# A change to a kernel

A Trainium2 kernel in raw Bass. Each change is traced through the code before it is run; then its result is given, and at the end why.

## The inputs

From the reference program:

~~~python
D_MODEL = 1024
BATCH = 1
SEQ = 256
DEPTH = 1
GRID_W = 64
N_DIFF_HEADS = 4
DIFF_HEAD_DIM = 64
DIFF_V_DIM = 2 * DIFF_HEAD_DIM
ROPE_THETA = 500000.0
ROPE_DIM = DIFF_HEAD_DIM // 4
Q_BLOCK = 128
N_NA_HEADS = 8
NA_HEAD_DIM = 64
NA_KR_MAX = 8
NA_KC = 16
A_QK_W = N_DIFF_HEADS * 2 * DIFF_HEAD_DIM
A_V_W = N_DIFF_HEADS * DIFF_V_DIM
B_W = N_NA_HEADS * NA_HEAD_DIM
IN_W = 2 * A_QK_W + A_V_W + 3 * B_W + 2 * D_MODEL
PEER_HEADS = 8
PEER_N_KEYS = 128
PEER_N_EXPERTS = PEER_N_KEYS * PEER_N_KEYS
PEER_QUERY_DIM = 256
PEER_TOPK = 16
PEER_TOKEN_BLOCK = 128
EPS = 1e-6
kernel_name = "hybrid_diffattn_natten_peer_block"
_drawn_inputs = setup_inputs
def setup_inputs(seed: int = 0) -> dict:
    key = jax.random.key(seed)
    ks = jax.random.split(key, 20)
    f32 = jnp.float32
    nrm = lambda k, shape, scale: jax.random.normal(k, shape, f32) * scale
    return {
        "x": nrm(ks[0], (BATCH, SEQ, D_MODEL), 1.0),
        "w_in": nrm(ks[1], (DEPTH, D_MODEL, IN_W), D_MODEL ** -0.5),
        "w_proj_a": nrm(ks[2], (DEPTH, A_V_W, D_MODEL), A_V_W ** -0.5),
        "w_proj_b": nrm(ks[3], (DEPTH, B_W, D_MODEL), B_W ** -0.5),
        "w_out": nrm(ks[4], (DEPTH, D_MODEL, D_MODEL), D_MODEL ** -0.5),
        "norm_mix": 1.0 + nrm(ks[5], (DEPTH, D_MODEL), 0.02),
        "norm_ffn": 1.0 + nrm(ks[6], (DEPTH, D_MODEL), 0.02),
        "norm_final": 1.0 + nrm(ks[7], (D_MODEL,), 0.02),
        "lambda_q1": nrm(ks[8], (DEPTH, DIFF_HEAD_DIM), 0.1),
        "lambda_k1": nrm(ks[9], (DEPTH, DIFF_HEAD_DIM), 0.1),
        "lambda_q2": nrm(ks[10], (DEPTH, DIFF_HEAD_DIM), 0.1),
        "lambda_k2": nrm(ks[11], (DEPTH, DIFF_HEAD_DIM), 0.1),
        "diff_subln": 1.0 + nrm(ks[12], (DEPTH, DIFF_V_DIM), 0.02),
        "na_rpb": nrm(ks[13], (DEPTH, N_NA_HEADS, 2 * NA_KR_MAX - 1, 2 * NA_KC - 1), 0.1),
        "peer_w_query": nrm(ks[14], (DEPTH, D_MODEL, PEER_HEADS * PEER_QUERY_DIM), D_MODEL ** -0.5),
        "peer_sub_keys": nrm(ks[15], (DEPTH, PEER_HEADS, 2, PEER_N_KEYS, PEER_QUERY_DIM // 2), (PEER_QUERY_DIM // 2) ** -0.5),
        "peer_u": nrm(ks[16], (DEPTH, PEER_N_EXPERTS, D_MODEL), D_MODEL ** -0.5),
        "peer_v": nrm(ks[17], (DEPTH, PEER_N_EXPERTS, D_MODEL), 0.5),
    }
def setup_inputs(seed=0):
    import zlib
    import numpy as np
    out = dict(_drawn_inputs(seed))
    spreads = {}
    factors = {'norm_final': 2.866, 'lambda_k1': 4.413, 'lambda_q2': 4.713}
    for name, (base, spread) in spreads.items():
        noise = np.random.default_rng([zlib.crc32(name.encode()), seed]).standard_normal(out[name].shape)
        drawn = base * np.exp(spread * noise) if base else spread * noise
        out[name] = __import__('jax').numpy.asarray(drawn.astype(out[name].dtype))
    for name, factor in factors.items():
        out[name] = (out[name] * factor).astype(out[name].dtype)
    return out
~~~

## The kernel

This version passes the check below. Parts that the changes do not touch are left out, as marked.

~~~python
from contextlib import ExitStack
import numpy as np
import concourse.bass as bass
from concourse import mybir
F32 = mybir.dt.float32
F32R = mybir.dt.float32r
BF16 = mybir.dt.bfloat16
U32 = mybir.dt.uint32
ALU = mybir.AluOpType
ACT = mybir.ActivationFunctionType
AX_X = mybir.AxisListType.X
P = 128
T = 256
TB = T // P
D = 1024
C = D // P
DH = 64
HA = 4
HB = 8
GRID_W, KC, KR_MAX = 64, 16, 8
ROWS = T // GRID_W
PH, NK, TOPK = 8, 128, 16
HP = PH * 2
EPS = 1e-6
LAM_INIT = 0.8 - 0.6 * float(np.exp(-0.0))
SCALE = DH ** -0.5
SINK = -3.0e38
MASKED = -1.0e30
T_QA, T_KA, T_VA = 0, HA, 2 * HA
T_QB = 3 * HA
T_KB, T_VB = T_QB + 4, T_QB + 8
T_GATE = T_QB + 12
T_PROJ = T_GATE + 16
T_OUT = T_PROJ + C
T_QUERY = T_OUT + C
T_U = T_QUERY + HP
NE_TILES = NK
T_V = T_U + NE_TILES
T_END = T_V + NE_TILES
RAW = 4
RING = 4
# ... lines 42 to 49 stand in the diff
    CONST[_name] = (_at, _at + _n)
    _at += _n
N_CONST = _at
def unit_slot(n):
# ... lines 54 to 59 stand in the diff
    return dve(t), len(same)
def build(nc, stream, vrows, const, cols, keys, bias, lamv, gfin, h1_dram, a_dram, out):
    with ExitStack() as top:
        def psum(name, shape):
            return top.enter_context(nc.psum_tensor(name, shape, F32))
        def sem(name):
            return top.enter_context(nc.semaphore(name))
# ... lines 67 to 74 stand in the diff
            xT = sbs(front, "xT", [P, C, T])
            rstd = sbs(front, "rstd", [P, T])
            with ExitStack() as mixer:
                qkT = sbs(mixer, "qkT", [P, 16, T])
                gates = sbs(mixer, "gates", [P, 16, T])
                vtok = sbs(mixer, "vtok", [P, TB, 8, P])
                biasm = sbs(mixer, "biasm", [P, TB, HB, T])
# ... lines 82 to 94 left out
            with ExitStack() as router:
# ... lines 96 to 109 left out
                eq = sbs(router, "eq", [P, PH * TOPK, TOPK])
# ... lines 111 to 123 stand in the diff
        with ExitStack() as uphase:
            xhi = sbs(uphase, "xhi", [P, C, T], F32R)
            xlo = sbs(uphase, "xlo", [P, C, T], F32R)
            routeT = sbs(uphase, "routeT", [P, 3, T])
# ... lines 128 to 141 stand in the diff
        pO = [psum("pO0", [P, 512]), psum("pO1", [P, 512])]
        pSS = psum("pSS", [P, 2, 512])
        pS = [pSS[:, 0, :], pSS[:, 1, :]]
        pT = [psum("pT0", [P, 512]), psum("pT1", [P, 512])]
# ... lines 146 to 152 stand in the diff
        lo_ready = sem("lo_ready")
        tile_done = sem("tile_done")
        evac_act = sem("evac_act")
        evac_dve = sem("evac_dve")
        dve_order = sem("dve_order")
        act_order = sem("act_order")
        squares = sem("squares")
        ssq_done = sem("ssq_done")
        meansq = sem("meansq")
        root = sem("root")
        normed = sem("normed")
        norm_hi = sem("norm_hi")
        norm_lo = sem("norm_lo")
# ... lines 166 to 170 left out
        bias_masked = sem("bias_masked")
# ... lines 172 to 192 left out
        h1_stored = sem("h1_stored")
        key_scores = sem("key_scores")
        sbank_taken = sem("sbank_taken")
        pick_max = sem("pick_max")
        pick_exp = sem("pick_exp")
# ... lines 198 to 200 left out
        onehot_ready = sem("onehot_ready")
        g_done = sem("g_done")
        gelu_done = sem("gelu_done")
        a_stored = [sem(f"a_stored{s}") for s in range(2)]
        a_landed = [sem(f"a_landed{s}") for s in range(4)]
        final_landed = sem("final_landed")
# ... lines 207 to 214 stand in the diff
        out_stored = sem("out_stored")
        block = top.enter_context(nc.Block())
# ... lines 217 to 239 stand in the diff
                    load(g * RAW + s, s, stream[bass.ds(g * RAW + s, 1)])
            sp.wait_ge(h1_taken, 4)
            sp.dma_start(h1_dram, h1tok[:]).then_inc(h1_stored, 16)
            with sp.Fori(T_U // RAW, T_V // RAW) as g:
                for s in range(RAW):
# ... lines 245 to 277 stand in the diff
                act.wait_ge(raw_landed[s], turn * 16)
                if isinstance(t, int) and t < RING:
# ... lines 280 to 312 stand in the diff
                    act.wait_ge(max_ready, n + 1)
# ... lines 314 to 325 left out
                if k in (T_GATE, T_GATE + 1, T_PROJ - 3, T_PROJ - 2):
                    j = {T_GATE: 0, T_GATE + 1: 1, T_PROJ - 3: 2, T_PROJ - 2: 3}[k]
                    act.wait_ge(y_full, j + 1)
                    half, b = j // 2, j % 2
                    act.activation(yhi[:, half * HA:(half + 1) * HA, b * P:(b + 1) * P], yf[:], ACT.Copy).then_inc(y_hi, 1)
            for k in range(T_PROJ, T_QUERY):
                hi_at(k + LEAD)
                if k < T_OUT:
# ... lines 334 to 349 stand in the diff
                if turns is not None:
                    act.wait_ge(a_stored[s2], turns)
                act.activation(ast[s2][:], pO[s2][:, 0:T], ACT.Gelu).then_inc(evac_act, 1)
            def store(i, s2, count):
                act.wait_ge(evac_act, count)
                act.dma_start(a_dram[bass.ds(i, 1)] if not isinstance(i, int) else a_dram[i], ast[s2][:]).then_inc(a_stored[s2], 16)
            base = evac_engine(T_U - 1)[1]
            for i in range(8):
                hi_at(T_U + i + LEAD)
                n = i
                act.wait_ge(key_scores, n + 1)
                b, q4 = n // 4, n % 4
# ... lines 362 to 391 stand in the diff
                act.activation(ghi[s % 2][:], wfull[s % 2][:], ACT.Copy).then_inc(ghi_ready, 1)
# ... lines 393 to 404 stand in the diff
            def link(ins):
                order[0] += 1
                ins.then_inc(dve_order, 1)
                dve.wait_ge(dve_order, order[0])
            def norm(k, gain0, full):
                dve.wait_ge(ssq_done, k)
# ... lines 411 to 426 stand in the diff
            dve.wait_ge(lam_exps, 1)
# ... lines 428 to 435 stand in the diff
                dve.wait_ge(probs_turned, n + 1)
# ... lines 437 to 462 left out
            for k in range(T_PROJ + 1):
# ... lines 464 to 467 left out
                    link(dve.tensor_tensor(rtmp[:, 0, :], qkT[:, k, :], K("cos"), ALU.mult))
                    dve.wait_ge(rot_done, k + 1)
                    link(dve.tensor_tensor(rtmp[:, 1, :], pM[k % 2][:, 0:T], K("sin"), ALU.mult))
# ... lines 471 to 485 left out
                for n in units_at(k, 0):
                    dve.wait_ge(scores_done, n + 1)
                    if n < UNITS_A:
                        link(dve.tensor_reduce(mx[:, n, :], pSS[:, :, 0:T], AX_X, ALU.max))
                        dve.tensor_scalar(nmx[:, n, :], mx[:, n, :], -SCALE, None, ALU.mult).then_inc(max_ready, 1)
# ... lines 491 to 497 stand in the diff
                                                 biasm[:, b, 2 * h:2 * h + 2, :], ALU.mult, ALU.add).then_inc(scores_taken, 1)
                        dve.wait_ge(scores_taken, n - UNITS_A + 1)
                        link(dve.tensor_reduce(mx[:, n, :], prob[:, n % 2, :, :], AX_X, ALU.max))
                        dve.tensor_scalar(nmx[:, n, :], mx[:, n, :], -1.0, None, ALU.mult).then_inc(max_ready, 1)
# ... lines 502 to 519 left out
            for k in range(T_PROJ, T_OUT):
# ... lines 521 to 530 left out
                dve.tensor_tensor(mlo[:, j, :], mfull[:, j % 2, :], mhi[:, j, :].bitcast(F32), ALU.subtract).then_inc(m_lo, 1)
                dve.wait_ge(m_lo, j + 1)
            for k in range(T_OUT, T_QUERY):
                j = k - T_OUT
                dve.wait_ge(tile_done, k + 1)
# ... lines 536 to 542 stand in the diff
                dve.tensor_copy(h1tok[:, b, q * 512:(q + 1) * 512], pT[j % 2][:]).then_inc(h1_taken, 1)
            def top16(vals, idx, src, work):
                link(dve.max(vals[:, 0:8], src))
                dve.max_index(idx[:, 0:8], vals[:, 0:8], src)
                link(dve.match_replace(work, vals[:, 0:8], src, SINK))
# ... lines 548 to 583 left out
            def one_hots(k, s):
                def row(a):
                    return routeT[:, a, bass.ds(k * GTOK, GTOK)].unsqueeze(2).to_broadcast([P, GTOK, P])
                io = iota[:].unsqueeze(1).to_broadcast([P, GTOK, P])
                dve.tensor_tensor(onehot[s][:, 1], row(1), io, ALU.is_equal).then_inc(dve_order, 1)
                dve.tensor_tensor(onehot[s][:, 0], row(0), io, ALU.is_equal).then_inc(dve_order, 1)
                dve.wait_ge(dve_order, k * 2 + (order[0] + 2))
# ... lines 591 to 607 stand in the diff
                dve.tensor_tensor(wfull[s % 2][:], aring[s][:], G[:, i, :] if isinstance(i, int) else G[:, bass.ds(i, 1), :], ALU.mult).then_inc(w_ready, 1)
            def low(i, s):
# ... lines 610 to 668 stand in the diff
                    pe.wait_ge(roped, k - 1)
                pe.matmul(pM[k % 2][:, 0:T], K("rot"), qkT[:, k, :], start=True, stop=True).then_inc(rot_done, 1)
# ... lines 671 to 724 left out
            def turn_y(j):
# ... lines 726 to 732 left out
                src = oA if half == 0 else oB
                last = None
# ... lines 735 to 751 stand in the diff
                    scores(n)
# ... lines 753 to 762 left out
            for k in range(T_PROJ, T_OUT):
                tile_wait(k)
                s = k % RING
                for half in range(2):
                    last = split_product(pO[k % 2][:, half * T:(half + 1) * T],
                                         [(whi[s][:, c, :], wlo[s][:, c, :], yhi[:, c, :], ylo[:, c, :]) for c in range(half * HA, (half + 1) * HA)])
                last.then_inc(tile_done, 1)
            pe.wait_ge(m_hi, C)
            pe.wait_ge(m_lo, C)
# ... lines 772 to 778 stand in the diff
                    pe.wait_ge(h1_taken, j - 1)
# ... lines 780 to 790 stand in the diff
            for i in range(8):
                b, q4 = i // 4, i % 4
                if i >= 2:
                    pe.wait_ge(sbank_taken, i - 1)
# ... lines 795 to 801 left out
            def u_tiles(start, stop, with_g):
                with pe.Fori(start // RING, stop // RING) as g:
                    for s in range(RING):
                        i = g * RING + s
                        pe.wait_ge(lo_ready, i + (T_U + 1))
# ... lines 807 to 814 stand in the diff
                            last.then_inc(g_done, 1)
            def turn_route(b):
                pe.wait_ge(routed, b + 1)
# ... lines 818 to 849 stand in the diff
        c[:, CONST[name][0]:CONST[name][1]] = a
    put("ident", np.eye(P, dtype=np.float32))
    put("iota", np.arange(P, dtype=np.float32)[None, :])
    put("ones", 1.0)
    put("iota16", np.arange(16, dtype=np.float32)[None, :])
    rope = DH // 4
    half = rope // 2
    inv = (np.float32(500000.0) ** (-np.arange(0, rope, 2, dtype=np.float32) / np.float32(rope))).astype(np.float32)
    ang = (np.arange(T, dtype=np.float32)[:, None] * inv[None, :]).astype(np.float32)
    rot = np.zeros((P, P), np.float32)
    cos = np.ones((P, T), np.float32)
    sin = np.zeros((P, T), np.float32)
# ... lines 862 to 884 left out
    stream = np.concatenate([tiles(np.asarray(w_in)[0]), tiles(w_proj), tiles(np.asarray(w_out)[0]),
                             tiles(np.asarray(peer_w_query)[0]), tiles(np.asarray(peer_u)[0].T)], axis=0)
    vrows = np.asarray(peer_v)[0].reshape(NE_TILES, P, C, P)
    xT = np.asarray(x)[0].T.reshape(C, P, T).transpose(1, 0, 2)
    cols = np.concatenate([np.asarray(norm_mix)[0].reshape(C, P).T, np.asarray(norm_ffn)[0].reshape(C, P).T,
                           np.asarray(diff_subln)[0].reshape(P, 1)], axis=1)
    keys = np.asarray(peer_sub_keys)[0].reshape(HP, NK, P).transpose(2, 0, 1)
    tok = np.arange(T)
    dr = tok[None, :] // GRID_W - tok[:, None] // GRID_W + KR_MAX - 1
    dc = np.clip(tok[None, :] % GRID_W - tok[:, None] % GRID_W + KC - 1, 0, 2 * KC - 2)
    bias = np.asarray(na_rpb)[0][:, dr, dc].reshape(HB, TB, P, T).transpose(2, 1, 0, 3)
# ... lines 896 to 904 left out
    a_dram = nc.dram_tensor("a_scratch", (NE_TILES, P, T), F32).ap()
# ... lines 906 to 911 left out
~~~

## The check

Each version is built for the chip and then run in the instruction-level simulator with its race detector on. The run must end, and the outputs must be finite and agree with the reference within bounds. A version can fail by a data race, a semaphore race, a deadlock, NaN or inf, wrong values, a read of memory that it has not written, or a refusal by the build. The simulator fills memory that was never written with NaN and refuses most reads of bytes that still belong to an earlier tile. The race detector takes semaphore waits and drains, with what follows from them, as order. Queue order serves between TensorE's matmuls and transposes, except in the row-tile case below; on another engine it does not order a compute instruction's write after an earlier compute instruction's read, whatever the distance. It also counts as data races, when nothing orders them, two engines on one PSUM bank and 32-partition quadrant, reads included; two matmuls from different row tiles of one tiling mode into one bank and quadrant; and two Pool instructions in which different Q7 cores both read or both write the same 16 partitions, the cores being counted from each operand's start partition. A wait on an engine's compute instruction covers its earlier compute instructions. Most reads of SBUF or PSUM bytes last written under another tensor's name are refused, padding included.

## Change 1, to the kernel above

~~~diff
--- before.py
+++ after.py
@@ -42,8 +42,10 @@
 LEAD = 3
 UNITS_A, UNITS_B = 8, 8
 SLOT_A, SLOT_B = T_QB, T_GATE
-U_PLAIN = NE_TILES // 2
-GTOK = T // (NE_TILES - U_PLAIN)
+G_FIRST = 60
+GTOK = 4
+G_STEPS = T // GTOK
+G_END = G_FIRST + G_STEPS
 CONST = {}
 _at = 0
 for _name, _n in (("ident", P), ("iota", P), ("rot", P), ("ones", P), ("cos", T), ("sin", T), ("iota16", 16), ("mask", GRID_W)):
@@ -54,6 +56,12 @@
     return SLOT_A + n if n < UNITS_A else SLOT_B + n - UNITS_A
 def units_at(slot, lag):
     return [n for n in range(UNITS_A + UNITS_B) if unit_slot(n) + lag == slot]
+def token_pair(t):
+    return T_VA <= t < T_QB or T_VB <= t < T_GATE
+def bank_of(t):
+    return (t // 2) % 2 if token_pair(t) else t % 2
+def last_use(t):
+    return max((x for x in range(t) if bank_of(x) == bank_of(t)), default=None)
 def evac_engine(t):
     dve = lambda x: x < T_VA or T_PROJ <= x < T_QUERY
     same = [x for x in range(t + 1) if dve(x) == dve(t)]
@@ -67,8 +75,10 @@
         def sbs(stack, name, shape, dt=F32):
             return stack.enter_context(nc.sbuf_tensor(name, shape, dt))
         raw = [sbs(top, f"raw{s}", [P, C, P]) for s in range(RAW)]
-        whi = [sbs(top, f"whi{s}", [P, C, P], F32R) for s in range(RING)]
-        wlo = [sbs(top, f"wlo{s}", [P, C, P], F32R) for s in range(RING)]
+        whis = sbs(top, "whis", [P, RING, C, P], F32R)
+        wlos = sbs(top, "wlos", [P, RING, C, P], F32R)
+        whi = [whis[:, s] for s in range(RING)]
+        wlo = [wlos[:, s] for s in range(RING)]
         with ExitStack() as front:
             cst = sbs(front, "cst", [P, N_CONST])
             col = sbs(front, "col", [P, 2 * C + 1])
@@ -111,13 +121,14 @@
                 route = sbs(router, "route", [P, TB, 3, PH, TOPK])
                 gsum = sbs(router, "gsum", [P, 2, PH])
                 h1tok = sbs(router, "h1tok", [P, TB, D])
-            small = sbs(front, "small", [P, 1])
+            ones = sbs(front, "ones", [P, P])
         G = sbs(top, "G", [P, NK, T])
         mx = sbs(top, "mx", [P, 16, 2])
         nmx = sbs(top, "nmx", [P, 16, 2])
         zs = sbs(top, "zs", [P, 16, 2])
         rz = sbs(top, "rz", [P, 16, 2])
         lam = sbs(top, "lam", [P, 8])
+        fin = sbs(top, "fin", [P, 8])
         ssA = sbs(top, "ssA", [P, 2, TB * HA])
         ident = sbs(top, "ident", [P, P])
         iota = sbs(top, "iota", [P, P])
@@ -128,14 +139,14 @@
             onehot = [sbs(uphase, f"onehot{s}", [P, 2, GTOK, P]) for s in range(2)]
             ast = [sbs(uphase, f"ast{s}", [P, T]) for s in range(2)]
         with ExitStack() as vphase:
+            htok = sbs(vphase, "htok", [P, TB, D])
+            gf = sbs(vphase, "gf", [P, D])
+            fsq = sbs(vphase, "fsq", [P, D])
+            glo = [sbs(vphase, f"glo{s}", [P, T], F32R) for s in range(2)]
+            vpad = sbs(vphase, "vpad", [P, T])
             aring = [sbs(vphase, f"aring{s}", [P, T]) for s in range(4)]
             wfull = [sbs(vphase, f"wfull{s}", [P, T]) for s in range(2)]
             ghi = [sbs(vphase, f"ghi{s}", [P, T], F32R) for s in range(2)]
-            glo = [sbs(vphase, f"glo{s}", [P, T], F32R) for s in range(2)]
-            zero = sbs(vphase, "zero", [P, 512], BF16)
-            gf = sbs(vphase, "gf", [P, D])
-            htok = sbs(vphase, "htok", [P, TB, D])
-            fin = sbs(vphase, "fin", [P, 8])
         def K(name):
             a, b = CONST[name]
             return cst[:, a:b]
@@ -146,7 +157,11 @@
         pM = [psum("pM0", [P, 512]), psum("pM1", [P, 512])]
         acc = [[pT[0], pT[1]], [pM[0], pM[1]]]
         raw_landed = [sem(f"raw_landed{s}") for s in range(RAW)]
+        x_landed = [sem("x_landed0"), sem("x_landed1")]
+        gains_landed = sem("gains_landed")
         const_landed = sem("const_landed")
+        ones_ready = sem("ones_ready")
+        squares_dve = sem("squares_dve")
         bias_landed = sem("bias_landed")
         keys_landed = sem("keys_landed")
         hi_ready = sem("hi_ready")
@@ -207,8 +222,10 @@
         w_ready = sem("w_ready")
         ghi_ready = sem("ghi_ready")
         glo_ready = sem("glo_ready")
-        zeroed = sem("zeroed")
+        vlo_ready = sem("vlo_ready")
         acc_done = sem("acc_done")
+        h2_ready = sem("h2_ready")
+        fin_sum = sem("fin_sum")
         fin_ms = sem("fin_ms")
         fin_root = sem("fin_root")
         out_ready = sem("out_ready")
@@ -217,23 +234,28 @@
         ngroups = (T_V - RAW) // RAW
         @block.sync
         def _(sp):
-            sp.dma_start(xT[:], const["xT"]).then_inc(const_landed, 16)
+            half = C // 2
+            for q in range(2):
+                sp.dma_start(xT[:, q * half:(q + 1) * half, :], const["xT"][:, q * half:(q + 1) * half, :]).then_inc(x_landed[q], 16)
+            sp.dma_start(raw[0][:], stream[0]).then_inc(raw_landed[0], 16)
+            sp.dma_start(col[:], cols).then_inc(gains_landed, 16)
+            for t in range(1, RAW):
+                sp.dma_start(raw[t][:], stream[t]).then_inc(raw_landed[t], 16)
             sp.dma_start(cst[:], const["cst"]).then_inc(const_landed, 16)
-            sp.dma_start(ident[:], const["cst"][:, 0:P]).then_inc(const_landed, 16)
-            sp.dma_start(iota[:], const["cst"][:, P:2 * P]).then_inc(const_landed, 16)
-            sp.dma_start(col[:], cols).then_inc(const_landed, 16)
+            sp.dma_start(ident[:], const["cst"][:, CONST["ident"][0]:CONST["ident"][1]]).then_inc(const_landed, 16)
+            sp.dma_start(iota[:], const["cst"][:, CONST["iota"][0]:CONST["iota"][1]]).then_inc(const_landed, 16)
             for s in range(4):
                 sp.dma_start(rtmp[:, s // 2, (s % 2) * DH:(s % 2 + 1) * DH], lamv[s:s + 1, :].to_broadcast([P, DH])).then_inc(const_landed, 16)
-            for t in range(RAW):
-                sp.dma_start(raw[t][:], stream[t]).then_inc(raw_landed[t], 16)
-            sp.dma_start(biasm[:], bias).then_inc(bias_landed, 16)
             def load(t, s, row):
                 sp.wait_ge(lo_ready, t - RAW + 1)
                 sp.dma_start(raw[s][:], row).then_inc(raw_landed[s], 16)
-            with sp.Fori(1, T_QUERY // RAW + 1) as g:
+            for t in range(RAW, 2 * RAW):
+                load(t, t % RAW, stream[t])
+            sp.dma_start(biasm[:], bias).then_inc(bias_landed, 16)
+            with sp.Fori(2, T_QUERY // RAW + 1) as g:
                 for s in range(RAW):
                     load(g * RAW + s, s, stream[bass.ds(g * RAW + s, 1)])
-            sp.wait_ge(norm_lo, 2)
+            sp.wait_ge(norm_lo, 2 * C)
             sp.dma_start(keysT[:], keys).then_inc(keys_landed, 16)
             with sp.Fori(T_QUERY // RAW + 1, T_U // RAW) as g:
                 for s in range(RAW):
@@ -245,33 +267,54 @@
                     load(g * RAW + s, s, stream[bass.ds(g * RAW + s, 1)])
             for s in range(RAW):
                 load(T_V + s, s, vrows[s:s + 1])
-            sp.wait_ge(tile_done, T_V)
-            sp.wait_ge(g_done, NE_TILES - U_PLAIN)
-            sp.wait_ge(h1_stored, 16)
             for s in range(2):
                 sp.wait_ge(a_stored[s], 16 * (NE_TILES // 2))
-            for s in range(4):
-                sp.dma_start(aring[s][:], a_dram[s]).then_inc(a_landed[s], 16)
+            lower, upper = slice(0, C // 2), slice(C // 2, C)
+            def load_v(i, s):
+                row = vrows[i] if isinstance(i, int) else vrows[bass.ds(i, 1)].rearrange("o p c n -> (o p) c n")
+                sp.wait_ge(lo_ready, i + (T_V - RAW + 1))
+                sp.dma_start(raw[s][:, lower, :], row[:, lower, :]).then_inc(raw_landed[s], 16)
+                sp.wait_ge(vlo_ready, i - RAW + 1)
+                sp.dma_start(raw[s][:, upper, :], row[:, upper, :]).then_inc(raw_landed[s], 16)
+                sp.wait_ge(w_ready, i - 3)
+                sp.dma_start(aring[s][:], a_dram[bass.ds(i, 1)] if not isinstance(i, int) else a_dram[i]).then_inc(a_landed[s], 16)
+            for s in range(RAW):
+                load_v(RAW + s, s)
+            sp.wait_ge(tile_done, T_V)
+            sp.wait_ge(h1_stored, 16)
             sp.dma_start(gf[:], gfin.to_broadcast([P, D])).then_inc(final_landed, 16)
             sp.dma_start(htok[:], h1_dram).then_inc(final_landed, 16)
-            with sp.Fori(1, NE_TILES // RAW) as g:
+            with sp.Fori(2, NE_TILES // RAW) as g:
                 for s in range(RAW):
-                    load(g * RAW + s + T_V, s, vrows[bass.ds(g * RAW + s, 1)])
-                    sp.wait_ge(w_ready, g * RAW + s - 3)
-                    sp.dma_start(aring[s][:], a_dram[bass.ds(g * RAW + s, 1)]).then_inc(a_landed[s], 16)
-            sp.wait_ge(out_ready, TB)
-            sp.dma_start(out, htok[:]).then_inc(out_stored, 16)
-            sp.wait_ge(out_stored, 16)
+                    load_v(g * RAW + s, s)
+            for b in range(TB):
+                sp.wait_ge(out_ready, b + 1)
+                sp.dma_start(out[:, b, :], htok[:, b, :]).then_inc(out_stored, 16)
+            sp.wait_ge(out_stored, 16 * TB)
         @block.gpsimd
         def _(pool):
+            pool.memset(ones[:], 1.0).then_inc(ones_ready, 1)
+            def low(t, s):
+                pool.wait_ge(hi_ready, t + 1)
+                pool.tensor_tensor(wlo[s], raw[s][:], whi[s].bitcast(F32), ALU.subtract).then_inc(lo_ready, 1)
+            for t in range(2 * RING):
+                low(t, t % RING)
             pool.wait_ge(bias_landed, 16)
-            pool.wait_ge(const_landed, 16 * 9)
-            bview = biasm[:].rearrange("p b h (r c) -> p (b h r) c", c=GRID_W)
-            pool.tensor_tensor(bview, bview, K("mask").unsqueeze(1).to_broadcast([P, TB * HB * ROWS, GRID_W]), ALU.add).then_inc(bias_masked, 1)
-            with pool.Fori(0, T_END // RING) as g:
+            pool.wait_ge(const_landed, 16 * 7)
+            bview = biasm[:].rearrange("p b h (r c) -> p b (h r) c", c=GRID_W)
+            mask = K("mask").unsqueeze(1).to_broadcast([P, HB, GRID_W])
+            for part in range(TB * ROWS):
+                view = bview[:, part // ROWS, (part % ROWS) * HB:(part % ROWS + 1) * HB, :]
+                pool.tensor_tensor(view, view, mask, ALU.add).then_inc(bias_masked, 1)
+                low(2 * RING + part, part % RING)
+            with pool.Fori(4, T_V // RING) as g:
+                for s in range(RING):
+                    low(g * RING + s, s)
+            with pool.Fori(T_V // RING, T_END // RING) as g:
                 for s in range(RING):
                     pool.wait_ge(hi_ready, g * RING + s + 1)
-                    pool.tensor_tensor(wlo[s][:], raw[s][:], whi[s][:].bitcast(F32), ALU.subtract).then_inc(lo_ready, 1)
+                    pool.tensor_tensor(wlo[s][:, 0:C // 2, :], raw[s][:, 0:C // 2, :], whi[s][:, 0:C // 2, :].bitcast(F32),
+                                       ALU.subtract).then_inc(lo_ready, 1)
         @block.scalar
         def _(act):
             def hi(t, s, turn):
@@ -280,33 +323,40 @@
                     pass
                 else:
                     act.wait_ge(tile_done, t - RING + 1)
-                act.activation(whi[s][:], raw[s][:], ACT.Copy).then_inc(hi_ready, 1)
+                act.activation(whi[s], raw[s][:], ACT.Copy).then_inc(hi_ready, 1)
+            def landings(t):
+                return t // RAW + 1 + max(0, t // RAW - T_V // RAW)
             def hi_at(t):
                 if t < T_END:
-                    hi(t, t % RING, t // RAW + 1)
+                    hi(t, t % RING, landings(t))
             def norm(k, full, sq):
                 act.wait_ge(meansq, k)
                 act.activation(rstd[:], rstd[:], ACT.Sqrt).then_inc(root, 1)
                 for c in range(C):
                     act.wait_ge(normed, C * (k - 1) + c + 1)
                     act.activation(xhi[:, c, :], full[:, c, :], ACT.Copy).then_inc(norm_hi, 1)
-            act.wait_ge(const_landed, 16 * 9)
-            act.activation(gates[:, 0:C, :], xT[:], ACT.Square).then_inc(squares, 1)
-            for t in range(LEAD):
-                hi_at(t)
+            act.preload_act_table(ACT.Sqrt)
+            act.wait_ge(x_landed[0], 16)
+            act.activation(gates[:, 0:C // 2, :], xT[:, 0:C // 2, :], ACT.Square).then_inc(squares, 1)
+            hi_at(0)
+            hi_at(1)
+            norm(1, qkT, gates)
+            hi_at(2)
             act.wait_ge(lam_sums, 1)
             act.activation(lam[:, 2:4], lam[:, 0:2], ACT.Exp).then_inc(lam_exps, 1)
-            norm(1, qkT, gates)
             for k in range(T_PROJ):
                 hi_at(k + LEAD)
-                if k >= T_VA:
+                if token_pair(k):
+                    if k % 2:
+                        act.wait_ge(tile_done, k + 1)
+                        v = k - 1 - T_VA if k < T_QB else k - 1 - T_VB + HA
+                        act.activation(vtok[:, :, v:v + 2, :], pO[bank_of(k)][:].rearrange("p (b v n) -> p b v n", b=TB, v=2),
+                                       ACT.Copy).then_inc(evac_act, 2)
+                elif k >= T_VA:
                     act.wait_ge(tile_done, k + 1)
-                    src = pO[k % 2][:, 0:T]
+                    src = pO[bank_of(k)][:, 0:T]
                     if k >= T_GATE:
                         act.activation(gates[:, k - T_GATE, :], src, ACT.Tanh, scale=0.5).then_inc(evac_act, 1)
-                    elif T_VA <= k < T_QB or T_VB <= k:
-                        v = k - T_VA if k < T_QB else k - T_VB + HA
-                        act.activation(vtok[:, :, v, :], src.rearrange("p (b n) -> p b n", b=TB), ACT.Copy).then_inc(evac_act, 1)
                     else:
                         act.activation(qkT[:, k - T_QB + 8, :], src, ACT.Copy).then_inc(evac_act, 1)
                 for n in units_at(k, 0):
@@ -334,16 +384,18 @@
                     j = k - T_PROJ
                     act.wait_ge(m_full, j + 1)
                     act.activation(mhi[:, j, :], mfull[:, j % 2, :], ACT.Copy).then_inc(m_hi, 1)
-            for c in range(C):
-                act.wait_ge(evac_dve, evac_engine(T_OUT + c)[1])
-                act.activation(gates[:, c, :], xT[:, c, :], ACT.Square).then_inc(squares, 1)
+                elif k == T_OUT:
+                    act.preload_act_table(ACT.Sqrt)
+                if k > T_OUT:
+                    act.wait_ge(evac_dve, evac_engine(k - 1)[1])
+                    act.activation(gates[:, k - 1 - T_OUT, :], xT[:, k - 1 - T_OUT, :], ACT.Square).then_inc(squares, 1)
+            act.wait_ge(evac_dve, evac_engine(T_QUERY - 1)[1])
+            act.activation(gates[:, C - 1, :], xT[:, C - 1, :], ACT.Square).then_inc(squares, 1)
             norm(2, qkT, gates)
             for k in range(T_QUERY, T_U):
                 hi_at(k + LEAD)
                 act.wait_ge(tile_done, k + 1)
                 act.activation(qp[:, k - T_QUERY, :], pO[k % 2][:, 0:T], ACT.Copy).then_inc(evac_act, 1)
-                if k >= T_QUERY + 4 and (k - T_QUERY) % 2 == 1:
-                    pass
             act.preload_act_table(ACT.Gelu)
             def gelu(t, i, s2, turns):
                 act.wait_ge(tile_done, t + 1)
@@ -362,30 +414,35 @@
                 act.activation(sc[:, b, q4 * 4:(q4 + 1) * 4, :], pS[n % 2].rearrange("p (h k) -> p h k", h=4), ACT.Copy).then_inc(sbank_taken, 1)
                 gelu(T_U + i, i, i % 2, None if i < 2 else 16 * (i // 2))
                 store(i, i % 2, base + i + 1)
-            place_exp = {20: 0, 40: 1}
-            i0 = 8
-            for stop in (20, 40, U_PLAIN):
+            def u_step(g, s):
+                i = g * 4 + s
+                hi(i + (T_U + LEAD), (s + LEAD) % RING, g + (T_U // RAW + (s + LEAD) // RAW + 1))
+                gelu(i + T_U, i, s % 2, (g * 2 + s // 2) * 16)
+                store(i, s % 2, i + (base + 1))
+                return i
+            for b, (i0, stop) in enumerate(((8, 20), (20, 40))):
                 with act.Fori(i0 // 4, stop // 4) as g:
                     for s in range(4):
-                        i = g * 4 + s
-                        hi(i + (T_U + LEAD), (s + LEAD) % RING, g + (T_U // RAW + (s + LEAD) // RAW + 1))
-                        gelu(i + T_U, i, s % 2, (g * 2 + s // 2) * 16)
-                        store(i, s % 2, i + (base + 1))
-                if stop in place_exp:
-                    b = place_exp[stop]
-                    act.wait_ge(pick_max, b + 1)
-                    act.activation(route[:, b, 2, :, :], route[:, b, 2, :, :], ACT.Exp).then_inc(pick_exp, 1)
-                    act.preload_act_table(ACT.Gelu)
-                i0 = stop
-            with act.Fori(U_PLAIN // 4, NE_TILES // 4) as g:
+                        u_step(g, s)
+                act.wait_ge(pick_max, b + 1)
+                act.activation(route[:, b, 2, :, :], route[:, b, 2, :, :], ACT.Exp).then_inc(pick_exp, 1)
+                act.preload_act_table(ACT.Gelu)
+            with act.Fori(40 // 4, G_FIRST // 4) as g:
                 for s in range(4):
-                    i = g * 4 + s
-                    hi(i + (T_U + LEAD), (s + LEAD) % RING, g + (T_U // RAW + (s + LEAD) // RAW + 1))
-                    gelu(i + T_U, i, s % 2, (g * 2 + s // 2) * 16)
-                    store(i, s % 2, i + (base + 1))
-                    act.wait_ge(g_done, i - U_PLAIN + 1)
-                    act.activation(G[:, :, bass.ds((i - U_PLAIN) * GTOK, GTOK)].rearrange("p i t -> p t i"),
+                    u_step(g, s)
+            with act.Fori(G_FIRST // 4, G_END // 4) as g:
+                for s in range(4):
+                    i = u_step(g, s)
+                    act.wait_ge(g_done, i - G_FIRST + 1)
+                    act.activation(G[:, :, bass.ds((i - G_FIRST) * GTOK, GTOK)].rearrange("p i t -> p t i"),
                                    pS[s % 2].rearrange("p (t i) -> p t i", t=GTOK), ACT.Copy).then_inc(sbank_taken, 1)
+            for s in range(4):
+                act.wait_ge(a_stored[s % 2], 16 * (s // 2 + 1))
+                act.dma_start(aring[s][:], a_dram[s]).then_inc(a_landed[s], 16)
+            with act.Fori(G_END // 4, NE_TILES // 4) as g:
+                for s in range(4):
+                    u_step(g, s)
+            act.preload_act_table(ACT.Sqrt)
             def w_hi(i, s):
                 act.wait_ge(w_ready, i + 1)
                 act.wait_ge(tile_done, i + (T_V - 1))
@@ -393,12 +450,18 @@
             with act.Fori(0, NE_TILES // 4 - 1) as g:
                 for s in range(4):
                     w_hi(g * 4 + s, s)
-                    hi(g * 4 + (s + T_V + LEAD), (s + LEAD) % RING, g + (T_V // RAW + (s + LEAD) // RAW + 1))
+                    hi(g * 4 + (s + T_V + LEAD), (s + LEAD) % RING, g * 2 + landings(T_V + s + LEAD))
             for i in range(NE_TILES - 4, NE_TILES):
                 w_hi(i, i)
                 hi_at(T_V + i + LEAD)
-            act.wait_ge(fin_ms, 1)
-            act.activation(fin[:, 2:4], fin[:, 0:2], ACT.Sqrt).then_inc(fin_root, 1)
+            for b in range(TB):
+                act.wait_ge(h2_ready, 2 * (b + 1))
+                if b:
+                    act.wait_ge(fin_sum, b)
+                act.activation(fsq[:], htok[:, b, :], ACT.Square, accum_out=fin[:, b:b + 1]).then_inc(fin_sum, 1)
+            for b in range(TB):
+                act.wait_ge(fin_ms, b + 1)
+                act.activation(fin[:, 4 + b:5 + b], fin[:, 2 + b:3 + b], ACT.Sqrt).then_inc(fin_root, 1)
         @block.vector
         def _(dve):
             order = [0]
@@ -411,16 +474,21 @@
                 dve.tensor_scalar(rstd[:], pM[0][:, 0:T], 1.0 / D, EPS, ALU.mult, ALU.add).then_inc(meansq, 1)
                 dve.wait_ge(root, k)
                 link(dve.reciprocal(rstd[:], rstd[:]))
-                for c in range(C):
-                    dve.scalar_tensor_tensor(full[:, c, :], xT[:, c, :], col[:, gain0 + c:gain0 + c + 1], rstd[:],
-                                             ALU.mult, ALU.mult).then_inc(normed, 1)
-                dve.wait_ge(normed, C * k)
-                for c in range(C):
-                    dve.wait_ge(norm_hi, C * (k - 1) + c + 1)
-                    ins = dve.tensor_tensor(xlo[:, c, :], full[:, c, :], xhi[:, c, :].bitcast(F32), ALU.subtract)
-                    if c == C - 1:
-                        ins.then_inc(norm_lo, 1)
-            dve.wait_ge(const_landed, 16 * 9)
+                for c in range(C + 1):
+                    if c < C:
+                        dve.scalar_tensor_tensor(full[:, c, :], xT[:, c, :], col[:, gain0 + c:gain0 + c + 1], rstd[:],
+                                                 ALU.mult, ALU.mult).then_inc(normed, 1)
+                    if c >= 1:
+                        done = C * (k - 1) + c
+                        dve.wait_ge(normed, done)
+                        dve.wait_ge(norm_hi, done)
+                        dve.tensor_tensor(xlo[:, c - 1, :], full[:, c - 1, :], xhi[:, c - 1, :].bitcast(F32), ALU.subtract).then_inc(norm_lo, 1)
+            dve.wait_ge(x_landed[1], 16)
+            dve.tensor_tensor(gates[:, C // 2:C, :], xT[:, C // 2:C, :], xT[:, C // 2:C, :], ALU.mult).then_inc(squares_dve, 1)
+            dve.wait_ge(x_landed[0], 16)
+            dve.wait_ge(gains_landed, 16)
+            norm(1, 0, qkT)
+            dve.wait_ge(const_landed, 16 * 7)
             for m in range(2):
                 link(dve.tensor_tensor(mtmp[:, m, 0:DH], rtmp[:, m, 0:DH], rtmp[:, m, DH:2 * DH], ALU.mult))
             dve.tensor_reduce(lam[:, 0:2], mtmp[:, :, 0:DH], AX_X, ALU.add).then_inc(lam_sums, 1)
@@ -428,8 +496,7 @@
             link(dve.tensor_tensor(lam[:, 4:5], lam[:, 3:4], lam[:, 2:3], ALU.subtract))
             link(dve.tensor_scalar(lam[:, 5:6], lam[:, 4:5], -LAM_INIT, None, ALU.add))
             link(dve.tensor_scalar(lam[:, 6:7], col[:, 2 * C:2 * C + 1], 1.0 - LAM_INIT, None, ALU.mult))
-            norm(1, 0, qkT)
-            dve.wait_ge(norm_lo, 1)
+            dve.wait_ge(norm_lo, C)
             def take_turned(n):
                 if n >= 2:
                     dve.wait_ge(pv_done, n - 1)
@@ -491,7 +558,7 @@
                     else:
                         h, b = (n - UNITS_A) % HA, (n - UNITS_A) // HA
                         if n == UNITS_A:
-                            dve.wait_ge(bias_masked, 1)
+                            dve.wait_ge(bias_masked, TB * ROWS)
                         if n - 2 >= UNITS_A:
                             dve.wait_ge(probs_turned, n - 1)
                         dve.scalar_tensor_tensor(prob[:, n % 2, :, :], pSS[:, :, 0:T], SCALE,
@@ -536,7 +603,7 @@
                 dve.scalar_tensor_tensor(xT[:, j, :], pO[k % 2][:, 0:T], 0.5, xT[:, j, :], ALU.mult, ALU.add).then_inc(evac_dve, 1)
             dve.wait_ge(evac_dve, evac_engine(T_QUERY - 1)[1])
             norm(2, C, qkT)
-            dve.wait_ge(norm_lo, 2)
+            dve.wait_ge(norm_lo, 2 * C)
             for j in range(4):
                 dve.wait_ge(h1_turned, j + 1)
                 b, q = j // 2, j % 2
@@ -591,17 +658,13 @@
                 dve.tensor_tensor(onehot[s][:, 1], onehot[s][:, 1], row(2), ALU.mult).then_inc(onehot_ready, 1)
             one_hots(0, 0)
             one_hots(1, 1)
-            n_steps = NE_TILES - U_PLAIN
+            n_steps = G_STEPS
             with dve.Fori(1, n_steps // 2) as g:
                 for s in range(2):
                     dve.wait_ge(g_done, g * 2 + s - 1)
                     one_hots(g * 2 + s, s)
             order[0] += 2 * n_steps
             dve.wait_ge(g_done, n_steps)
-            dve.wait_ge(tile_done, T_V)
-            for s in range(2):
-                dve.wait_ge(a_stored[s], 16 * (NE_TILES // 2))
-            dve.memset(zero[:], 0.0).then_inc(zeroed, 1)
             dve.wait_ge(sbank_taken, 8 + n_steps)
             def weights(i, s, turn):
                 dve.wait_ge(a_landed[s], turn * 16)
@@ -610,59 +673,70 @@
                 dve.wait_ge(w_ready, i + 1)
                 dve.wait_ge(ghi_ready, i + 1)
                 dve.tensor_tensor(glo[s % 2][:], wfull[s % 2][:], ghi[s % 2][:].bitcast(F32), ALU.subtract).then_inc(glo_ready, 1)
+            def v_low(i, s):
+                dve.wait_ge(hi_ready, i + (T_V + 1))
+                dve.tensor_tensor(wlo[s][:, C // 2:C, :], raw[s][:, C // 2:C, :], whi[s][:, C // 2:C, :].bitcast(F32),
+                                  ALU.subtract).then_inc(vlo_ready, 1)
             weights(0, 0, 1)
             weights(1, 1, 1)
+            for i in range(LEAD):
+                v_low(i, i)
             with dve.Fori(0, NE_TILES // 4 - 1) as g:
                 for s in range(4):
                     low(g * 4 + s, s)
                     dve.wait_ge(glo_ready, g * 4 + s + 1)
                     weights(g * 4 + s + 2, (s + 2) % 4, g + ((s + 2) // 4 + 1))
+                    v_low(g * 4 + s + LEAD, (s + LEAD) % RING)
             for i in range(NE_TILES - 4, NE_TILES):
                 low(i, i)
                 dve.wait_ge(glo_ready, i + 1)
                 if i + 2 < NE_TILES:
                     weights(i + 2, (i + 2) % 4, (i + 2) // 4 + 1)
+                if i + LEAD < NE_TILES:
+                    v_low(i + LEAD, (i + LEAD) % RING)
             dve.wait_ge(final_landed, 32)
-            dve.wait_ge(acc_done, 1)
             for b in range(TB):
+                dve.wait_ge(acc_done, b + 1)
                 for q in range(2):
-                    link(dve.tensor_tensor(htok[:, b, q * 512:(q + 1) * 512], acc[b][q][:], htok[:, b, q * 512:(q + 1) * 512], ALU.add))
+                    part = htok[:, b, q * 512:(q + 1) * 512]
+                    dve.tensor_tensor(part, acc[b][q][:], part, ALU.add).then_inc(h2_ready, 1)
             for b in range(TB):
-                sq = G[:, 0:4, :].rearrange("p a b -> p (a b)")
-                link(dve.tensor_tensor(sq, htok[:, b], htok[:, b], ALU.mult))
-                link(dve.tensor_reduce(fin[:, 4 + b:5 + b], sq, AX_X, ALU.add))
-            dve.tensor_scalar(fin[:, 0:2], fin[:, 4:6], 1.0 / D, EPS, ALU.mult, ALU.add).then_inc(fin_ms, 1)
-            dve.wait_ge(fin_root, 1)
-            link(dve.reciprocal(fin[:, 6:8], fin[:, 2:4]))
+                dve.wait_ge(fin_sum, b + 1)
+                dve.tensor_scalar(fin[:, 2 + b:3 + b], fin[:, b:b + 1], 1.0 / D, EPS, ALU.mult, ALU.add).then_inc(fin_ms, 1)
+            dve.wait_ge(h2_ready, 2 * TB)
             for b in range(TB):
+                dve.wait_ge(fin_root, b + 1)
+                link(dve.reciprocal(fin[:, 6 + b:7 + b], fin[:, 4 + b:5 + b]))
                 dve.scalar_tensor_tensor(htok[:, b], htok[:, b], fin[:, 6 + b:7 + b], gf[:], ALU.mult, ALU.mult).then_inc(out_ready, 1)
         @block.tensor
         def _(pe):
-            def split_product(dst, terms):
+            def split_product(dst, terms, norm_base=None):
                 last = None
                 for c, (sh, sl, mh, ml) in enumerate(terms):
+                    if norm_base is not None:
+                        pe.wait_ge(norm_lo, norm_base + c + 1)
                     for q, (st, mv) in enumerate(((sh, mh), (sh, ml), (sl, mh))):
                         last = pe.matmul(dst, st, mv, start=(c == 0 and q == 0), stop=(c == len(terms) - 1 and q == 2))
                 return last
             def tile_wait(t):
                 pe.wait_ge(lo_ready, t + 1)
-                if t >= 2:
-                    by_dve, count = evac_engine(t - 2)
+                if last_use(t) is not None:
+                    by_dve, count = evac_engine(last_use(t))
                     pe.wait_ge(evac_dve if by_dve else evac_act, count)
-            def tile(s, bank, mh, ml):
-                return split_product(pO[bank][:, 0:T], [(whi[s][:, c, :], wlo[s][:, c, :], mh[:, c, :], ml[:, c, :]) for c in range(C)])
-            def token_tile(s, bank):
+            def tile(s, bank, mh, ml, norm_base=None):
+                return split_product(pO[bank][:, 0:T], [(whi[s][:, c, :], wlo[s][:, c, :], mh[:, c, :], ml[:, c, :]) for c in range(C)], norm_base)
+            def token_tiles(s, bank):
                 last = None
                 for b in range(TB):
                     tok = slice(b * P, (b + 1) * P)
-                    last = split_product(pO[bank][:, tok], [(xhi[:, c, tok], xlo[:, c, tok], whi[s][:, c, :], wlo[s][:, c, :]) for c in range(C)])
+                    last = split_product(pO[bank][:, b * 2 * P:(b + 1) * 2 * P],
+                                         [(xhi[:, c, tok], xlo[:, c, tok], whis[:, s:s + 2, c, :], wlos[:, s:s + 2, c, :]) for c in range(C)])
                 return last
-            def sum_of_squares(k):
-                last = None
-                for c in range(C):
-                    pe.wait_ge(squares, 1 if k == 1 else 1 + c + 1)
-                    last = pe.matmul(pM[0][:, 0:T], K("ones"), gates[:, c, :], start=c == 0, stop=c == C - 1)
-                last.then_inc(ssq_done, 1)
+            def square_sum(c, sem, count):
+                pe.wait_ge(sem, count)
+                ins = pe.matmul(pM[0][:, 0:T], ones[:], gates[:, c, :], start=c == 0, stop=c == C - 1)
+                if c == C - 1:
+                    ins.then_inc(ssq_done, 1)
             def rotate(k):
                 pe.wait_ge(evac_dve, k + 1)
                 if k >= 2:
@@ -735,17 +809,21 @@
                 for h in range(HA):
                     last = pe.transpose(pT[j % 2][:, h * P:(h + 1) * P], src[:, b, h, :], ident[:])
                 last.then_inc(y_turned, 1)
-            pe.wait_ge(const_landed, 16 * 9)
-            sum_of_squares(1)
-            pe.wait_ge(norm_lo, 1)
-            pe.wait_ge(norm_hi, C)
+            pe.wait_ge(ones_ready, 1)
+            for c in range(C):
+                square_sum(c, squares if c < C // 2 else squares_dve, 1)
             for k in range(T_PROJ):
-                tile_wait(k)
-                if T_VA <= k < T_QB or T_VB <= k < T_GATE:
-                    last = token_tile(k % RING, k % 2)
+                if token_pair(k):
+                    if k % 2 == 0:
+                        tile_wait(k)
+                    else:
+                        pe.wait_ge(lo_ready, k + 1)
+                        token_tiles(k % RING - 1, bank_of(k)).then_inc(tile_done, 2)
                 else:
-                    last = tile(k % RING, k % 2, xhi, xlo)
-                last.then_inc(tile_done, 1)
+                    tile_wait(k)
+                    tile(k % RING, bank_of(k), xhi, xlo, 0 if k == 0 else None).then_inc(tile_done, 1)
+                if k == 0:
+                    pe.wait_ge(const_landed, 16 * 7)
                 if 1 <= k <= T_VA:
                     rotate(k - 1)
                 for n in units_at(k, 0):
@@ -772,7 +850,10 @@
             for k in range(T_OUT, T_QUERY):
                 tile_wait(k)
                 tile(k % RING, k % 2, mhi, mlo).then_inc(tile_done, 1)
-            sum_of_squares(2)
+                if k >= T_OUT + 2:
+                    square_sum(k - T_OUT - 2, squares, 1 + k - T_OUT - 1)
+            for c in (C - 2, C - 1):
+                square_sum(c, squares, 1 + c + 1)
             for j in range(4):
                 b, q = j // 2, j % 2
                 if j >= 2:
@@ -780,11 +861,9 @@
                 for c in range(4):
                     last = pe.transpose(pT[j % 2][:, c * P:(c + 1) * P], xT[:, q * 4 + c, b * P:(b + 1) * P], ident[:])
                 last.then_inc(h1_turned, 1)
-            pe.wait_ge(norm_hi, 2 * C)
-            pe.wait_ge(norm_lo, 2)
             for k in range(T_QUERY, T_U):
                 tile_wait(k)
-                tile(k % RING, k % 2, xhi, xlo).then_inc(tile_done, 1)
+                tile(k % RING, k % 2, xhi, xlo, C if k == T_QUERY else None).then_inc(tile_done, 1)
             pe.wait_ge(keys_landed, 16)
             pe.wait_ge(evac_act, evac_engine(T_U - 1)[1])
             n = 0
@@ -807,8 +886,8 @@
                         pe.wait_ge(evac_act, i + (base - 1))
                         tile(s, s % 2, xhi, xlo).then_inc(tile_done, 1)
                         if with_g:
-                            pe.wait_ge(onehot_ready, i - U_PLAIN + 1)
-                            pe.wait_ge(sbank_taken, i - U_PLAIN + 7)
+                            pe.wait_ge(onehot_ready, i - G_FIRST + 1)
+                            pe.wait_ge(sbank_taken, i - G_FIRST + 7)
                             for tok in range(GTOK):
                                 last = pe.matmul(pS[s % 2][:, tok * P:(tok + 1) * P], onehot[s % 2][:, 1, tok, :], onehot[s % 2][:, 0, tok, :],
                                                  start=True, stop=True)
@@ -818,32 +897,36 @@
                 for a in range(3):
                     last = pe.transpose(pM[b][:, a * P:(a + 1) * P], route[:, b, a].rearrange("p h k -> p (h k)"), ident[:])
                 last.then_inc(route_turned, 1)
-            u_tiles(8, U_PLAIN, False)
+            u_tiles(8, G_FIRST, False)
             turn_route(0)
             turn_route(1)
-            u_tiles(U_PLAIN, NE_TILES, True)
-            pe.wait_ge(zeroed, 1)
+            u_tiles(G_FIRST, G_END, True)
+            u_tiles(G_END, NE_TILES, False)
             pe.wait_ge(route_taken, 2)
             pe.wait_ge(h1_taken, 4)
-            for b in range(TB):
-                for q in range(2):
-                    pe.matmul(acc[b][q][:], zero[:, 0:P], zero[:], start=True, stop=False)
-            with pe.Fori(0, NE_TILES // RING) as g:
+            def v_tile(i, s, first=False, final=False):
+                pe.wait_ge(lo_ready, i + (T_V + 1))
+                pe.wait_ge(vlo_ready, i + 1)
+                pe.wait_ge(glo_ready, i + 1)
+                vh = whi[s].rearrange("p c n -> p (c n)")
+                vl = wlo[s].rearrange("p c n -> p (c n)")
+                last = None
+                for b in range(TB):
+                    wh, wl = ghi[s % 2][:, b * P:(b + 1) * P], glo[s % 2][:, b * P:(b + 1) * P]
+                    for n, (st, mv) in enumerate(((wh, vh), (wh, vl), (wl, vh))):
+                        for q in range(2):
+                            last = pe.matmul(acc[b][q][:], st, mv[:, q * 512:(q + 1) * 512], start=first and n == 0, stop=final and n == 2)
+                    if final:
+                        last.then_inc(acc_done, 1)
+                if not final:
+                    last.then_inc(tile_done, 1)
+            for s in range(RING):
+                v_tile(s, s, first=s == 0)
+            with pe.Fori(1, NE_TILES // RING - 1) as g:
                 for s in range(RING):
-                    pe.wait_ge(lo_ready, g * RING + (s + T_V + 1))
-                    pe.wait_ge(glo_ready, g * RING + s + 1)
-                    vh = whi[s][:].rearrange("p c n -> p (c n)")
-                    vl = wlo[s][:].rearrange("p c n -> p (c n)")
-                    for b in range(TB):
-                        wh, wl = ghi[s % 2][:, b * P:(b + 1) * P], glo[s % 2][:, b * P:(b + 1) * P]
-                        for st, mv in ((wh, vh), (wh, vl), (wl, vh)):
-                            for q in range(2):
-                                last = pe.matmul(acc[b][q][:], st, mv[:, q * 512:(q + 1) * 512], start=False, stop=False)
-                    last.then_inc(tile_done, 1)
-            for b in range(TB):
-                for q in range(2):
-                    last = pe.matmul(acc[b][q][:], zero[:, 0:P], zero[:], start=False, stop=True)
-            last.then_inc(acc_done, 1)
+                    v_tile(g * RING + s, s)
+            for s in range(RING):
+                v_tile(NE_TILES - RING + s, s, final=s == RING - 1)
 def constants():
     c = np.zeros((P, N_CONST), np.float32)
     def put(name, a):
~~~

### Trace

1. Hunks in order.
- Constants: `G_FIRST = 60`, `GTOK = 4`, `G_STEPS = 64`, `G_END = 124`; new `token_pair`, `bank_of`, `last_use`.
- `whi`/`wlo` become slices of `whis`/`wlos`.
- `small` in `front` becomes `ones` [P, P]; `fin` moves to `top`.
- `vphase` is reordered: `htok`, `gf`, `fsq`, `glo`, `vpad`, `aring`, `wfull`, `ghi`.
- Semaphores: `x_landed`, `gains_landed`, `ones_ready`, `squares_dve`, `vlo_ready`, `h2_ready`, `fin_sum` are added; `zeroed` goes.
- SP: earlier loads, V tiles landing in halves, output stored per block.
- Pool: `memset(ones)`, mask in eight parts, lower-half lows for V.
- ACT: landings, paired evacuation, squares interleaved, G steps, first `aring` loads.
- DVE: half the squares, per-chunk `norm_lo`, `v_low`, new ending.
- PE: paired token tiles, `square_sum` with `ones`, `v_tile` with start/stop flags.

2. Tile numbers: T_VA = 8, T_QB = 12, T_KB = 16, T_VB = 20, T_GATE = 24, T_PROJ = 40, T_OUT = 48, T_QUERY = 56, T_U = 72, T_V = 200, T_END = 328.
Banks for 8..11 are 0,0,1,1, and `last_use(8)` = 6, `last_use(10)` = 7, `last_use(12)` = 9. Tile 9 is evacuated with `then_inc(evac_act, 2)`, so the count `evac_engine(9)` covers the pair.
Does a pair fit its bank? `pO[bank][:, b*256:(b+1)*256]` fills 512 fp32, exactly one 2 KiB bank, and the two groups run one after the other. The second group's start clears bits but not data, and the first is complete by then. This closes.

3. Landing counts for V. Tile 200 is one whole DMA: `landings(200)` = 51. Tile 204 arrives as two DMAs: 52 + 1 = 53. Tile 208: 53 + 2 = 55. The Fori form gives `g * 2 + landings(T_V + s + LEAD)`; g = 0, s = 1 is tile 204, 53, and g = 1 is 55.
Can the two DMAs of a tile satisfy the wait early? The wait asks for the total of both, and the next tile's load waits for `lo_ready` of this tile, which follows its `hi`. The count closes.

4. The `vphase` layout against `uphase`. `xhi` 8 KiB lies under `htok`; `xlo` 8 KiB under `gf` and `fsq`; `routeT` 3 KiB under `glo` 2 KiB plus `vpad` 1 KiB; `onehot0` 4 KiB under `aring`; `onehot1` under `wfull` and `ghi`.
ACT loads `aring` after `act.wait_ge(g_done, i - G_FIRST + 1)` reached 64, so the one-hots have been read. `htok` and `gf` are loaded after `sp.wait_ge(tile_done, T_V)`. `glo` over `routeT` is written by DVE, the engine that read it, after `dve.wait_ge(g_done, n_steps)`, and each one-hot's completion fed `g_done`. `vpad` is never read. This closes.

5. Squares in the second norm. At k the PE takes c = k − 50 and waits for `1 + k - T_OUT - 1` = k − 48; at k = 50 that is 2, the opening square plus c = 0. ACT's square of c = 0 is issued in its iteration k = 49, after DVE's evacuation of tile 48. PE has finished tile 49 without needing it, so no cycle appears.

6. The new operand `ones`. Who owns its bytes?
The line is `ones = sbs(front, "ones", [P, P])`, indented level with `with ExitStack() as mixer:` and `with ExitStack() as router:`, and it stands after both. By then those two stacks have exited and their tensors are released.
In `front` only `cst`, `col`, `xT` and `rstd` remain live ahead of it. The next free bytes are those where `mixer` began: its first tensor is `qkT = sbs(mixer, "qkT", [P, 16, T])`, 16 KiB per partition. So `ones`, 512 bytes, lies on `qkT[:, 0, 0:128]`.

7. Is address reuse certain here? Without it, `raw`/`whis`/`wlos` take 48 KiB and `G` takes 128 KiB. Four mixer tensors alone (`qkT` 16, `gates` 16, `vtok` 8, `biasm` 16) take 56 KiB. The total is 232 KiB, above the 208 KiB or so that the Trainium skill's SBUF page gives as usable on trn2. So closed stacks are reused. The wait `sp.wait_ge(norm_lo, 2 * C)` before the load of `keysT` fits the router lying over the mixer too. The left-out mixer lines can add tensors after `qkT`, but they do not move its start.

8. First use of `ones`. Pool runs `pool.memset(ones[:], 1.0).then_inc(ones_ready, 1)`. PE waits for `ones_ready` and reads `ones` in eight `square_sum` matmuls, the last raising `ssq_done`. DVE's `norm(1, 0, qkT)` waits for `ssq_done` ≥ 1, then writes `full[:, c, :]`, that is `qkT[:, 0, :]` at c = 0. The first read is good and the overwrite is ordered after it.

9. Second use. During tiles 0..7, `qkT[:, k, :]` is evacuated and roped, so the same 512 bytes are again written under the name `qkT`. No later line writes `ones`: the single memset is the only writer printed, and it stands at the head of Pool's stream.
At k = T_OUT + 2 = 50, PE runs `square_sum(0, squares, 2)`, whose matmul takes `ones[:]` as stationary operand. Those bytes were last written as `qkT`.
Before the change the stationary was `K("ones")`, inside the live `cst`, which shared bytes with nothing in the mixer. The check refuses most reads of bytes last written under another tensor's name.

10. Could it show earlier as a race? The last `qkT[:, 0]` writes are DVE's in the projection phase, and PE waits on `evac_dve` and on the later products before tile 50. The next `qkT` writes, in `norm(2, C, qkT)`, come after `ssq_done` ≥ 2. So both sides look ordered. If the read were allowed, the sum would be weighted by stale query values, which is wrong output, but the refusal comes first.

11. Remaining places, briefly. `v_tile` starts each of four separate banks with `first and n == 0`, covering the full bank, so the removed zero matmuls are not needed. `h2_ready` ≥ 2(b + 1) precedes ACT's square of `htok[:, b]`, and DVE's overwrite follows `fin_root`, which follows `fin_sum`. The Pool mask parts each raise `bias_masked`, and DVE waits for 8. `fsq` has no earlier reader. None of these fails before tile 50.

12. Weighing: the fault in steps 6 to 9 depends on no schedule. PE's second sum of squares reads `ones` after `qkT` has taken its bytes. The forecast is a refused read of another tensor's data; the remaining doubt is the allocator's exact placement.

Verdict before the run: it reads memory that it has not written, or goes out of bounds (chance of passing: 13 in 100).

### Result

The version read memory that it had not written, or went out of bounds.

~~~text
RuntimeError: Attempt to read data for sbuf tensor ones (id: 51) accessed memory that's potentially conflicting with
  - qkT (line 76, 
~~~

## Trying a fix

Step 6 names the overlap and step 9 the read: the message's `ones` (id 51) is PE's stationary operand in the second sum of squares, and `qkT` (line 76) is the tensor that took its bytes. The message is cut after "line 76,". A repair can give that sum constants still owned by their tensor. `K("ones")` in the live `cst` does so without moving an address.

~~~diff
--- before.py
+++ after.py
@@ -733,7 +733,7 @@
                                          [(xhi[:, c, tok], xlo[:, c, tok], whis[:, s:s + 2, c, :], wlos[:, s:s + 2, c, :]) for c in range(C)])
                 return last
-            def square_sum(c, sem, count):
+            def square_sum(c, sem, count, stationary):
                 pe.wait_ge(sem, count)
-                ins = pe.matmul(pM[0][:, 0:T], ones[:], gates[:, c, :], start=c == 0, stop=c == C - 1)
+                ins = pe.matmul(pM[0][:, 0:T], stationary, gates[:, c, :], start=c == 0, stop=c == C - 1)
                 if c == C - 1:
                     ins.then_inc(ssq_done, 1)
@@ -812,5 +812,5 @@
             pe.wait_ge(ones_ready, 1)
             for c in range(C):
-                square_sum(c, squares if c < C // 2 else squares_dve, 1)
+                square_sum(c, squares if c < C // 2 else squares_dve, 1, ones[:])
             for k in range(T_PROJ):
                 if token_pair(k):
@@ -852,7 +852,7 @@
                 tile(k % RING, k % 2, mhi, mlo).then_inc(tile_done, 1)
                 if k >= T_OUT + 2:
-                    square_sum(k - T_OUT - 2, squares, 1 + k - T_OUT - 1)
+                    square_sum(k - T_OUT - 2, squares, 1 + k - T_OUT - 1, K("ones"))
             for c in (C - 2, C - 1):
-                square_sum(c, squares, 1 + c + 1)
+                square_sum(c, squares, 1 + c + 1, K("ones"))
             for j in range(4):
                 b, q = j // 2, j % 2
~~~

The first sum still uses the early `ones`, read before `norm(1, 0, qkT)` may overwrite it. The second reads `cst`, which PE knows has landed from `const_landed` ≥ 112 after tile 0, and which the version before the change also read there. No tensor moves and no semaphore count changes. The risk is a later fault that the refusal hid, in the V phase's split loads, the overlays or the new ending; the counts checked there close. Chance of passing: 77 in 100.

The patched version passed the check.

The run confirms that the second norm's sum was the refused read: with only its operand changed to `K("ones")`, the check passes. The patch cures the fault and adds no wait. It gives up nothing of the change: the first sum keeps its early `ones`. The constant now stands in two tensors. The patched version was not run on a chip.

## Why change 1 failed

The rule comes from the check: most reads of bytes last written under another tensor's name are refused. Bytes of a closed stack go to the next allocation, so a tensor placed there stays good only until its bytes are written under another tensor's name. Before the change both sums read `K("ones")` inside `cst`, which is allocated before `mixer` opens and so shares no bytes with the mixer's tensors. `G`, allocated after `front` closes, can take the bytes of `cst`, but the printed lines write it only after both sums.

A chip would be harmed: by the code, the stationary operand would hold query values instead of 1.0, giving a wrong mean square. Not run.

The trace in hindsight. Steps 6 to 9 decided it, and they hold; step 7's sum recounts to 232 KiB. The refusal settles the doubt in step 12 about the allocator's placement, and the pass of the patched version settles which sum was refused. The order claimed in step 10 rests partly on lines left out, among them those of the `roped` semaphore.

To carry over. When a tensor is allocated in an outer stack after inner stacks have closed, check for every read of it that the last write to those bytes was made to this tensor. If a tensor that shares them has been written since, the read needs a cure: for example a fresh write first, made once the other tensor's data is no longer needed, or, as here, constants still owned by their tensor as the operand.
